# A change to a kernel

A Trainium2 kernel in raw Bass. Each change is traced through the code before it is run; then its result is given, and at the end why.

## The inputs

From the reference program:

~~~python
D_MODEL = 1024
BATCH = 1
SEQ = 1024
DEPTH = 1
CTX_LEN = 256
GRID_W = 64
D_MIX = D_MODEL
D_CONV = D_MIX // 2
D_RWKV = D_MIX - D_CONV
RWKV_HEAD = 64
RWKV_HEADS = D_RWKV // RWKV_HEAD
W_LORA = 64
A_LORA = 64
G_LORA = 128
N_DIR = 2
D_FF = ((8 * D_MODEL // 3 + 127) // 128) * 128
PROJ = 3 * D_CONV + 3 * D_RWKV + W_LORA + A_LORA + G_LORA
RMS_EPS = 1e-6
GN_EPS = 64e-5
DECAY_SCALE = math.exp(-0.5)
HEAD_DIM = 64
FOX_HEADS = 8
SB_HEADS = 4
POOL_GROUPS = 4
POOL_WINDOWS = (2, 4, 8, 16)
POOL_GROUP_DIM = 64
FOX_W = FOX_HEADS * HEAD_DIM
SB_W = SB_HEADS * HEAD_DIM
POOL_W = POOL_GROUPS * POOL_GROUP_DIM
D_MIX_2 = FOX_W + POOL_W + SB_W
Q_BLOCK = 128
EPS = 1e-6
NEG = -1e30
IN_SPLITS = (
    FOX_W, FOX_W, FOX_W, FOX_W,
    FOX_HEADS,
    POOL_W, POOL_W,
    SB_W, SB_W, SB_W, SB_W,
)
D_IN = sum(IN_SPLITS)
_drawn_inputs = setup_inputs
def setup_inputs(seed=0):
    out = dict(first_inputs(seed))
    for name, value in second_inputs(seed + 1).items():
        if name != "x":
            out[name + "_2"] = value
    return out
def setup_inputs(seed=0):
    import zlib
    import numpy as np
    out = dict(_drawn_inputs(seed))
    spreads = {}
    factors = {'ctx': 8.0,
     'c_ctx': 8.0,
     'ada_b': 3.484,
     'rw_w0': 2.736,
     'rw_w_up': 7.157,
     'rw_k_k': 8.0,
     'rw_k_a': 7.414,
     'rw_ln_g': 4.995,
     'rw_ln_b': 8.0,
     'ffn_conv_b': 8.0,
     'norm_g_2': 5.069,
     'q_norm_g_2': 8.0,
     'k_norm_g_2': 8.0,
     'pool_scale_2': 8.0}
    for name, (base, spread) in spreads.items():
        noise = np.random.default_rng([zlib.crc32(name.encode()), seed]).standard_normal(out[name].shape)
        drawn = base * np.exp(spread * noise) if base else spread * noise
        out[name] = __import__('jax').numpy.asarray(drawn.astype(out[name].dtype))
    for name, factor in factors.items():
        out[name] = (out[name] * factor).astype(out[name].dtype)
    return out
~~~

## The kernel

This version passes the check below. Parts that the changes do not touch are left out, as marked.

~~~python
import numpy as np
import concourse.bass as bass
import concourse.mybir as mybir
from contextlib import ExitStack
F32 = mybir.dt.float32
F32R = mybir.dt.float32r
BF16 = mybir.dt.bfloat16
ALU = mybir.AluOpType
ACT = mybir.ActivationFunctionType
P = 128
D = 1024
KD = D // P
SEQ, CTX = 1024, 256
TOK = CTX + SEQ
HEAD = 64
CH = 512
PAIRS = CH // P
NFF = 22
GRID_W = 64
GRID_H = SEQ // GRID_W
C = 64
NCTX, NSEQ = CTX // C, SEQ // C
STEPS = NCTX + NSEQ
SLOTS = STEPS + NCTX
DECAY_SCALE = float(np.exp(-0.5))
RMS_EPS, GN_EPS = 1e-6, 64e-5
BANK = 512
# ... lines 28 to 36 left out
CONS = {}
# ... lines 38 to 42 left out
NCON, NKEPT = _at, CONS["tri"][0]
# ... lines 44 to 65 left out
def product(nc, out, w_hi, w_lo, x_hi, x_lo, nk, cols):
    for k in range(nk):
        for n, (w, x) in enumerate(((w_hi, x_hi), (w_hi, x_lo), (w_lo, x_hi))):
            last = nc.tensor.matmul(out, w[:, k, :], x[:, k, cols], start=(k == 0 and n == 0),
                                    stop=(k == nk - 1 and n == 2))
    return last
def projections(nc, d, t):
# ... lines 73 to 77 left out
    JOBS = [(g, x) for g in range(3) for x in range(2)]
    NJ = len(JOBS)
# ... lines 80 to 93 left out
    TILES = [(("w", 0), None, 0), (("g", 0), None, 1), (("v", 0), None, 2), (("k", 0), ("w", 0), 0), (("r", 0), ("g", 0), 1)]
    slot = {name: s for name, _, s in TILES}
# ... lines 96 to 107 left out
    before = {name: old for name, old, _ in TILES}
# ... lines 109 to 116 left out
    with ExitStack() as st:
        sem = Sems(nc, st, "b_")
        sb = lambda n, s, dt=F32: st.enter_context(nc.sbuf_tensor("b_" + n, s, dt))
        raw = t["raw_in"]
# ... lines 121 to 130 left out
        r, k, v, kk, wa = (tmp[:, i] for i in range(5))
# ... lines 132 to 135 left out
        ops = flat[:, 0:8 * BANK].rearrange("p (s n a c) -> p s n a c", s=2, a=4, c=C)
        th = flat[:, 8 * BANK:12 * BANK].rearrange("p (s a c) -> p s a c", s=2, a=2)
        cum, pinv, kd = (flat[:, (12 + 2 * i) * BANK:(14 + 2 * i) * BANK].rearrange("p (s c) -> p s c", s=2) for i in range(3))
# ... lines 139 to 151 left out
        pre = [[t["h_spare"][:, x, :, P * i:P * (i + 1)] for i in range(2)] for x in range(2)]
        block_bank = (ps[PS_HEADS], ps[PS_NORM])
        quarter = lambda h, b: slice(HEAD * h + HEAD // 2 * b, HEAD * h + HEAD // 2 * (b + 1))
        conv_w, k_k, r_k, k_a = t["v_conv_a_w"], t["v_k_k"], t["v_r_k"], t["v_k_a"]
        cols = lambda g: slice(GROUPS[g][0], GROUPS[g][0] + GROUPS[g][1])
        seq = lambda g: slice(BANK * (g - 1), BANK * g)
        width = lambda g: GROUPS[g][1]
        job = lambda m, j: m * NJ + (j + 1)
        block = st.enter_context(nc.Block())
        @block.sync
        def _(sp):
            def load_w(name):
                i = tile_no[name]
                sp.wait_ge(sem("lo"), i)
                sp.dma_start(raw, d["w1"][i]).then_inc(sem("raw"), 16)
            def store_job(m, j):
                g, x = JOBS[j]
# ... lines 169 to 176 stand in the diff
            def store_vt(m):
                sp.wait_ge(sem("vt"), m * 3 + 3)
                for c in range(2):
                    for h in range(2):
                        rows, heads = slice(C * c, C * c + C), slice(HEAD * h, HEAD * h + HEAD)
                        for s0, n in ((0, STEPS), (STEPS, NCTX)):
                            dst = d["vts"][s0:s0 + n, heads, m, :].rearrange("(j c) s v -> c s j v", c=2)[c]
                            sp.dma_start(dst, vt[rows, 0:n // 2, heads]).then_inc(sem("vt_stored"), 16)
            def store_conv(c):
                sp.wait_ge(sem("read_d"), dve_read[("cb", c, 2)])
                sp.dma_start(d["mixd"][:, c], y).then_inc(sem("conv_stored"), 16)
            def load_lora(m):
                if m:
                    sp.wait_ge(sem("p_lora"), m * NJ)
# ... lines 191 to 213 left out
            sp.dma_start(d["sgs"], sq[:, 0:SEQ]).then_inc(sem("sg_stored"), 16)
# ... lines 215 to 235 left out
                load_w(("v", n + 1) if n + 1 < PAIRS else ("cx", n))
                store_vt(n)
                store_conv(c)
            m = PAIRS - 1
# ... lines 240 to 246 stand in the diff
                    sp.dma_start(pre[x][i], d["ops"][x, :, slot:slot + 2, :, C:3 * C].rearrange("p j q z -> p (j q) z")).then_inc(sem(f"pre{x}{i}"), 16)
            store_job(m, 2)
            store_bonus(m)
            store_job(m, 3)
            store_job(m, 4)
            for i in range(2):
                for x in range(2):
                    sp.wait_ge(sem(f"raw_blocks{x}"), i + 1)
                    for h in range(2):
                        for b in range(2):
# ... lines 257 to 267 stand in the diff
        @block.tensor
        def _(pe):
            def sums(g):
# ... lines 271 to 289 left out
                        mm = nc.tensor.matmul(modps[:, n, :], mod_rows[:, P * n:P * (n + 1)], t["c_ident"][0:2, 0:2], start=True, stop=True)
# ... lines 291 to 342 left out
                                 stop=True).then_inc(sem("p_norms"), 1)
            def scan_blocks(x, i):
                pe.wait_ge(sem(f"pre{x}{i}"), 16)
# ... lines 346 to 359 stand in the diff
            for g in (1, 2):
                dense("w", 0, g)
                dense("g", 0, g)
# ... lines 363 to 424 left out
        def _(act):
# ... lines 426 to 429 left out
                act.wait_ge(sem("raw"), 16 * (i + 1))
# ... lines 431 to 451 left out
                        act.wait_ge(sem("made"), job(m, 2 * g + 1))
# ... lines 453 to 474 left out
                    act.wait_ge(sem("made"), job(m, j - 2))
# ... lines 476 to 481 left out
                act.wait_ge(sem("cum"), job(m, j))
# ... lines 483 to 529 left out
            for x, g in (("w", 0), ("w", 1), ("g", 1), ("w", 2), ("g", 2)):
                src = there(x, 0, g)
# ... lines 532 to 615 left out
        def _(pool):
# ... lines 617 to 625 left out
            def parts(m, j):
                g, x = JOBS[j]
                s, n = j % 2, width(g)
                pool.wait_ge(sem("cum"), job(m, j))
                TT(th[:, s, 0, 0:n], cum[:, s, 0:n], th[:, s, 0, 0:n], ALU.subtract).then_inc(sem("cex"), 1)
                pool.wait_ge(sem("kk"), m * 3 + (g + 1))
# ... lines 632 to 673 left out
        def _(dve):
# ... lines 675 to 691 left out
            def sums(m, j):
# ... lines 693 to 695 left out
                flat = [cum[:, s, 0:n], t["c_reset"][:, x, 0:n], th[:, s, 0, 0:n]]
                out, reset, data = flat if x == 0 else [a[:, ::-1] for a in flat]
                nc.vector.tensor_tensor_scan(out, reset, data, 0.0, ALU.mult, ALU.add).then_inc(sem("cum"), 1)
                TS(kd[:, s, 0:n], th[:, s, 1, 0:n], k_a[:, m:m + 1], ka1[:, m:m + 1], ALU.mult, ALU.add).then_inc(sem("km"), 1)
            def products(m, j):
                g, x = JOBS[j]
                s, (at, n) = j % 2, GROUPS[g]
# ... lines 703 to 720 stand in the diff
                    dve.wait_ge(sem("made"), job(n - 1, 2 * g + 1))
                elif g == 0:
                    dve.wait_ge(sem("sg_stored"), 16)
                TS(kk[:, cols(g)], k[:, cols(g)], k_k[:, n:n + 1], None, ALU.mult).then_inc(sem("kk_raw"), 1)
                dve.wait_ge(sem("kk_raw"), n * 3 + (g + 1))
                TT(sq[:, cols(g)], kk[:, cols(g)], kk[:, cols(g)], ALU.mult).then_inc(sem("sq"), 1)
            def normed(n, g):
# ... lines 728 to 732 left out
                TT(kk[:, cols(g)], kk[:, cols(g)], rn[:, cols(g)], ALU.mult).then_inc(sem("kk"), 1)
# ... lines 734 to 883 left out
def scan(nc, d, t):
    DIRS, HEADS = range(2), range(2)
    ROWS = [slice(HEAD * h, HEAD * h + HEAD) for h in HEADS]
# ... lines 887 to 893 stand in the diff
        ring = lambda n, s, many: [[sb(f"{n}{x}{i}", s) for i in range(many)] for x in DIRS]
        hc = sb("hc", [P, KD // 2, 2, SEQ], F32R)
        op_ring = ring("op", [P, PAIRS, 4 * C], 3)
        op = [[slot[:].rearrange("p q (a c) -> p a q c", a=4) for slot in op_ring[x]] for x in DIRS]
        bk = ring("bk", [P, PAIRS, 2, C], 2)
        y = sb("y", [P, PAIRS, SEQ])
        with ExitStack() as early:
            pre_ring = [[early.enter_context(nc.sbuf_tensor(f"c_pre{x}{i}", [P, 2, PAIRS, 2 * C], F32)) for i in range(2)] for x in DIRS]
# ... lines 902 to 904 left out
        vz = ring("vz", [P, 2, PAIRS, C], 3)
        lm = ring("lm", [P, 2, PAIRS, 2, C], 2)
        ud = ring("ud", [P, BATCH, PAIRS, C], 2)
        td = ring("td", [P, BATCH, PAIRS, C], 2)
        sc = ring("sc", [P, PAIRS, C], 2)
        yd, = zip(*ring("yd", [P, PAIRS, HB], 1))
        gg, = zip(*ring("gg", [P, PAIRS, C], 1))
        s1, = zip(*ring("s1", [P, PAIRS, C], 1))
        pre = [[slot[:].rearrange("p j q (a c) -> p a j q c", a=2) for slot in pre_ring[x]] for x in DIRS]
        raw, = zip(*ring("raw", [P, BATCH, PAIRS, C], 1))
        nb = sb("nb", [P, HB * (HB + 1)])
        ui = sb("ui", [P, HB * (HB + 1)])
        ti = sb("ti", [P, HB, HB])
        mul = sb("mul", [P, 2048])
        wi = sb("wi", [P, HB // 2 * HB // 2])
        bank = [[st.enter_context(nc.psum_tensor(f"c_ps{x}{n}", [P, BANK], F32)) for n in range(4)] for x in DIRS]
        S = lambda name, x: sem(f"{name}{x}")
        half = lambda ap, w=0: ap[:, PAIRS * C * w:PAIRS * C * (w + 1)].rearrange("p (q c) -> p q c", q=PAIRS)
        quad = lambda ap: ap[:].rearrange("p (q w c) -> p q w c", q=PAIRS, w=2)
        first = lambda ap: ap[:, 0:PAIRS * HB].rearrange("p (q c) -> p q c", q=PAIRS)
        z_out = lambda x, h: half(bank[x][2 + h], 1)
        slot_of = lambda x, s: (s, SLOTS - 1 - s)[x]
# ... lines 927 to 933 stand in the diff
        pres = {s: 2 * ((s + 10) // BATCH) + (s + 10) % BATCH for s in range(STEPS)
                if (s + 10) % BATCH < 2 and (s + 10) // BATCH < NBATCH}
        block = st.enter_context(nc.Block())
        @block.sync
        def _(sp):
            def wait(name, x, value):
                if value > 0:
                    sp.wait_ge(S(name, x), value)
            def load(x, u):
                slot = slot_of(x, u)
# ... lines 944 to 950 stand in the diff
                done = sem(f"w1_raw{n}") if n < 3 else t["ahead"](f"w1_{n}")
                sp.dma_start(w1_raw[:, n % 2], d["w_out"][n // 2][:, n % 2, 0:KD // 2]).then_inc(done, 16)
            def load_conv():
                for k in range(KD // 2):
                    sp.dma_start(hc[:, k, 1].bitcast(F32), d["mixd"][:, k]).then_inc(sem(f"hc{k}"), 16)
            def load_pre(i):
                for x in DIRS:
                    wait("p_pre", x, i - 3)
                    slot = min(slot_of(x, 2 * i), slot_of(x, 2 * i + 1))
                    sp.dma_start(pre_ring[x][i % 2][:].rearrange("p j q z -> p (j q) z"),
                                 d["ops"][x, :, slot:slot + 2, :, C:3 * C].rearrange("p j q z -> p (j q) z")).then_inc(S(f"pre{i % 2}_", x), 16)
            def store_raw(T):
                for x in DIRS:
                    wait("raw", x, 2 * T)
# ... lines 965 to 968 left out
            def load_blocks(T):
                if T:
                    sp.wait_ge(sem("pb"), 128 * T)
                    sp.wait_ge(sem("w_last"), T)
                sp.dma_start(nb[:, 0:HB * HB], d["pb"][T].rearrange("x h b n r c -> (x h b n) (r c)")).then_inc(sem("nb"), 16)
            def store_blocks(T):
                sp.wait_ge(sem("ui"), T + 1)
                sp.dma_start(d["ub"][T].rearrange("x h b n r c -> (x h b n) (r c)"), ui[:, 0:HB * HB]).then_inc(sem("ub"), 16)
                sp.wait_ge(sem("ti"), T + 1)
                sp.dma_start(d["tb"][T].rearrange("x h b n r c -> (x h b n) (r c)"), ti[:].rearrange("p r c -> p (r c)")).then_inc(sem("tb"), 16)
            def load_inverse(T):
                def of_diag(x, src):
                    for h in HEADS:
                        for b in range(2):
                            sp.dma_start(ud[x][T % 2][quarter(h, b), :, :, cols32(b)].rearrange("p j q c -> p (j q) c"),
# ... lines 984 to 990 stand in the diff
                sp.wait_ge(sem("ub"), 16 * (T + 1))
                of_level(1, d["ub"])
                of_diag(0, d["ub"])
                sp.wait_ge(sem("tb"), 16 * (T + 1))
                of_level(0, d["tb"])
                of_diag(1, d["tb"])
            def step(s):
                for x in DIRS:
                    if s + 2 < STEPS:
# ... lines 1000 to 1011 left out
                if s == 11:
                    for x in DIRS:
                        wait("p_pre", x, 2 * NBATCH - 2)
# ... lines 1015 to 1019 left out
                if s in pres:
                    if pres[s] % 2:
                        store_raw(pres[s] // 2)
                    if pres[s] + 2 < 2 * NBATCH:
                        load_pre(pres[s] + 2)
            load_blocks(0)
            for x in DIRS:
                load(x, 0)
            load_pre(2)
# ... lines 1029 to 1034 stand in the diff
            load_blocks(1)
            sp.wait_ge(sem("clear"), 1)
            store_blocks(0)
            load_inverse(0)
            load_pre(6)
            load_pre(7)
            for s in range(STEPS):
# ... lines 1042 to 1079 stand in the diff
                wait(f"inv{u // BATCH % 2}_", x, 96 * (u // BATCH // 2 + 1))
                j = place(x, u)
# ... lines 1082 to 1089 stand in the diff
                j = place(x, u)
                for q in range(PAIRS):
                    for h in HEADS:
# ... lines 1093 to 1165 stand in the diff
                if more:
                    both_dirs(last_u, u)
        @block.scalar
        def _(act):
            def wait(name, x, value):
                if value > 0:
                    act.wait_ge(S(name, x), value)
            def copy(out, src, scale=1.0):
                return nc.scalar.activation(out, src, ACT.Copy, scale=scale)
            def blocks(x, i):
                wait("p_pre", x, i - 1)
                if i >= 4:
                    act.wait_ge(sem("pb"), 128 * (i // 2 - 1))
                j = i % 2 * 2
                copy(raw[x][:, j:j + 2].rearrange("p j q c -> p (j q c)"), bank[x][3][:]).then_inc(S("raw", x), 1)
            def token_major(x, u):
                wait("p_bk", x, u + 1)
                copy(bk[x][u % 2][:].rearrange("p q h c -> p (q h c)"), bank[x][0][:]).then_inc(S("bk", x), 1)
            def level_y(x, u):
                wait("p_yd", x, u + 1)
                copy(yd[x][:], first(bank[x][0])).then_inc(S("yd", x), 1)
            def last_u(x, u):
                wait("p_u", x, u + 1)
                for h in HEADS:
                    a = copy(ud[x][u // BATCH % 2][quarter(h, x), place(x, u), :, cols32(1 - x)],
                             first(bank[x][3])[quarter(h, x)], -1.0)
                a.then_inc(S("u", x), 1)
            def chain_g(x, s):
                wait("p_g", x, s + 1)
                copy(gg[x][:], half(bank[x][2])).then_inc(S("gg", x), 1)
# ... lines 1196 to 1202 stand in the diff
                copy(y[:, :, tokens(x, s)], half(bank[x][2], 1)).then_inc(S("yo", x), 1)
            def both_dirs(part, *a):
                for x in DIRS:
                    part(x, *a)
            both_dirs(token_major, 0)
            for i in (2, 3, 4, 5):
                both_dirs(blocks, i)
            both_dirs(level_y, 0)
            both_dirs(last_u, 0)
            for s in range(STEPS):
                u, more = s + 1, s + 1 < STEPS
                if more:
# ... lines 1215 to 1226 left out
        def _(dve):
            TT, TS, STT = nc.vector.tensor_tensor, nc.vector.tensor_scalar, nc.vector.scalar_tensor_tensor
            def wait(name, x, value):
                if value > 0:
                    dve.wait_ge(S(name, x), value)
            def chain_y(x, s):
                wait("p_y", x, s + 1 - NCTX)
                wait("yo", 1 - x, 2 * MET - 1 - s - NCTX + 1)
                part = y[:, :, tokens(x, s)]
                TT(part, part, half(bank[x][2], 1), ALU.add).then_inc(S("yo", x), 1)
# ... lines 1237 to 1239 left out
                tick[0] += 1
                dve.wait_ge(sem("inv_op"), tick[0])
            def triangles(x, u):
                wait("p_lm", x, u + 1)
# ... lines 1244 to 1249 stand in the diff
                TT(sc[x][1 - s % 2][:], s1[x][:], bc(t["pend"][:, x, slot_of(x, s)], 2, C), ALU.mult).then_inc(S("sc", x), 1)
            def tiles(buf, m, row, col):
                n, size = HB // (2 * m), 2 * m * (HB + 1)
                start = row * HB + col
                part = buf[:, 0:n * size].rearrange("p (b z) -> p b z", z=size)
                end = start + m * HB
                if end > size:
                    return buf[:, start:end].rearrange("p (b i c) -> p b i c", b=1, c=HB)[:, :, :, 0:m]
                return part[:, :, start:end].rearrange("p b (i c) -> p b i c", c=HB)[:, :, :, 0:m]
            def dot(out, left, right, negate):
                rows, js, cols = *left.shape[1:], right.shape[2]
# ... lines 1261 to 1263 left out
            def dots(out, left, right, negate):
# ... lines 1265 to 1268 left out
                for j in range(m):
                    last = TT(cube(term(j)), bc(left[:, :, :, j], 3, m), bc(right[:, :, j], 2, m), ALU.mult)
# ... lines 1271 to 1277 left out
            def blocks(T, part):
                m = HB // 2
                w = wi[:].rearrange("p (i k) -> p i k", i=m)
                top, low = slice(0, m // 2), slice(m // 2, m)
                n12, u11, u12, u22 = (tiles(*a)[:, 0] for a in ((nb, m, 0, m), (ui, m, 0, 0), (ui, m, 0, m), (ui, m, m, m)))
                w8 = wi[:, 0:2 * 64].rearrange("p (b i k) -> p b i k", b=2, i=8)
                if part == 0:
                    dve.wait_ge(sem("nb"), 16 * (T + 1))
                    if T:
                        dve.wait_ge(sem("ub"), 16 * T)
                        dve.wait_ge(sem("ti"), T)
                    diag = lambda buf: buf[:, 1:HB * HB:2 * (HB + 1)]
                    done(TS(diag(ui), diag(nb), -1.0, None, ALU.mult))
                    for z in (2, 4):
                        n = HB // (2 * z)
                        flat_w = wi[:, 0:n * z * z]
                        dots(flat_w, tiles(nb, z, 0, z), tiles(ui, z, z, z), True)
                        dots(tiles(ui, z, 0, z), tiles(ui, z, 0, 0), flat_w.rearrange("p (b i k) -> p b i k", b=n, i=z), False)
                    for b in range(2):
                        dot(w8[:, b], tiles(nb, 8, 0, 8)[:, b], tiles(ui, 8, 8, 8)[:, b], False)
                if part == 1:
                    for b in range(2):
                        dot(tiles(ui, 8, 0, 8)[:, b], tiles(ui, 8, 0, 0)[:, b], w8[:, b], True)
                    dot(w[:, :, top], n12[:, :, top], u22[:, top, top], False)
                if part == 2:
                    dot(w[:, :, low], n12, u22[:, :, low], False)
                    dve.sem_inc(sem("w_last"), 1)
                    dot(u12[:, low], u11[:, low, low], w[:, low], True)
                if part == 3:
                    dot(u12[:, top], u11[:, top], w, True)
                    dve.sem_inc(sem("ui"), 1)
# ... lines 1309 to 1323 left out
            for s in range(STEPS):
# ... lines 1325 to 1333 left out
                T, part = (s + 7) // BATCH, (s + 7) % BATCH
# ... lines 1335 to 1337 left out
        def _(pool):
# ... lines 1339 to 1353 left out
def mix_up(nc, d, t):
    G = range(2)
    CONV = KD // 2
    PLAIN = 2
    ROWS = GRID_H // 2
    cols = lambda g: slice(BANK * g, BANK * (g + 1))
    UP_FIRST = [(0, 0), (1, 0), (0, 1), (1, 1)]
    with ExitStack() as st:
        sem = Sems(nc, st, "e_")
        sb = lambda n, s, dt=F32: st.enter_context(nc.sbuf_tensor("e_" + n, s, dt))
# ... lines 1364 to 1373 left out
        raw = sb("raw_up", [P, 2, KD, P])
# ... lines 1375 to 1398 left out
        FIRST = (A11, A12, S1, A22)
        made = lambda slot, i: i + 1 if slot in FIRST else i - PLAIN + 1
# ... lines 1401 to 1426 left out
        def _(sp):
# ... lines 1428 to 1437 left out
            sp.dma_start(sg, d["sgs"]).then_inc(sem("gate_in"), 16)
# ... lines 1439 to 1441 left out
                sp.dma_start(bonus[j], d["mixd"][:, CONV + j]).then_inc(sem(f"bonus_in{j}"), 16)
# ... lines 1443 to 1481 left out
        def _(pe):
# ... lines 1483 to 1613 left out
        def _(act):
# ... lines 1615 to 1654 left out
                act.wait_ge(sem("pre"), KD * g + k + 1)
# ... lines 1656 to 1695 left out
                    act.wait_ge(sem("raw"), 16 * i)
# ... lines 1697 to 1699 left out
                    act.wait_ge(sem("pre"), 2 * KD)
# ... lines 1701 to 1811 left out
                    pool.wait_ge(sem("raw"), 16 * i)
# ... lines 1813 to 1910 left out
                    ).then_inc(sem("pre"), 1)
# ... lines 1912 to 2079 left out
    z_hi, z_lo, z_raw, raw = mem["z_hi"], mem["z_lo"], mem["z_raw"], t["raw_down"]
# ... lines 2081 to 2091 left out
    cols = lambda g: slice(BANK * g, BANK * (g + 1))
# ... lines 2093 to 2103 left out
    grid, acc, act_g, last = t["grid"], t["conv_sum"], mem["gated"], NFF - 1
# ... lines 2105 to 2127 left out
        rows = slice(2 * n, 2 * n + 2)
        sp.dma_start(x[:, rows, cols(g)], d["x1s"][:, rows, cols(g)]).then_inc(sem(f"x_in{g}"), 16)
    def store_x3(sp, g, n):
        rows = slice(2 * n, 2 * n + 2)
# ... lines 2132 to 2324 left out
    TT, STT = nc.vector.tensor_tensor, nc.vector.scalar_tensor_tensor
# ... lines 2326 to 2425 left out
def attention(nc, d, t):
    QT = SEQ // P
    SB, FOX = 2, 4
# ... lines 2429 to 2433 left out
    FF, PX, PG = "ff", ("px0", "px1"), ("pg0", "pg1")
    AHEAD = [(FF, 0), (PX[0], 0), (PG[0], 0), (PX[1], 0), (PG[1], 0)]
    START = [(FF, 0), (PX[0], 0), (FF, 1), (PX[0], 1)]
    TILES = [n for n, _ in AHEAD] + [f"{n}{m}" for m in range(TURNS) for n in "qkvg"]
# ... lines 2438 to 2450 left out
    cols = lambda g: slice(BANK * g, BANK * (g + 1))
    head = lambda h: slice(HEAD * h, HEAD * (h + 1))
    keys = lambda p: P * (p + 1)
    parts = lambda p: [(at, min(keys(p), at + BANK)) for at in range(0, keys(p), BANK)]
# ... lines 2455 to 2461 left out
    with ExitStack() as st:
        sem = Sems(nc, st, "g_")
        sb = lambda n, s, dt=F32: st.enter_context(nc.sbuf_tensor("g_" + n, s, dt))
        x, raw_down = t["x"], t["raw_down"]
        raw = raw_down[:, :, 0:KD]
        w_hi, w_lo = ([t["w_2"][:, :, 2 * P * i + P * a:2 * P * i + P * (a + 1)] for i in range(2)] for a in range(2))
        with nc.sbuf_tensor("g_z_hi", [P, NFF, BANK], F32R) as z_hi:
# ... lines 2469 to 2494 left out
        sc, px = logits, pt[:].rearrange("p x b c -> p x (b c)")
# ... lines 2496 to 2539 left out
                sp.wait_ge(down["sem"](f"w_lo{w}"), down["units"] // 2)
# ... lines 2541 to 2551 left out
            sp.wait_ge(sem("cum"), 1)
# ... lines 2553 to 2593 left out
        def _(pe):
            def bank_free(c):
                if c > 3:
                    pe.wait_ge(sem("read"), c - 3 if c <= NAHEAD else c)
# ... lines 2598 to 2618 left out
                pe.wait_ge(sem("read"), chunk[(f"v{m}", g)] + 1)
# ... lines 2620 to 2636 left out
                    pe.wait_ge(sem("read"), chunk[(f"k{n}", p // 4)] + 1)
# ... lines 2638 to 2649 left out
            def turn_weights(i, h):
# ... lines 2651 to 2655 left out
                src = s2 if n < FOX else sc
# ... lines 2657 to 2683 left out
                    pe.wait_ge(sem("read"), len(CHUNKS))
# ... lines 2685 to 2726 left out
            pe.wait_ge(sem("read"), NAHEAD)
# ... lines 2728 to 2754 left out
        def _(act):
# ... lines 2756 to 2770 left out
            def gate(n, g, dst):
                src = there(n, g)
                A(dst[:, cols(g)], src, ACT.Tanh, scale=0.5)
                A(sq[:, 0, cols(g)], src, ACT.Copy).then_inc(sem("read"), 1)
# ... lines 2775 to 2783 left out
                      ).then_inc(sem("read"), 1)
# ... lines 2785 to 2794 left out
                    A(vt[m % 2][:, 4 * g:4 * g + 4].rearrange("p b c -> p (b c)"), there(f"t{m}", g), ACT.Copy).then_inc(sem("read"), 1)
# ... lines 2796 to 2799 left out
                        act.wait_ge(sem("read"), chunk[(("sq", "sk")[x] + str(m), 1)] + 1)
# ... lines 2801 to 2826 left out
            act.wait_ge(down["sem"]("x3_stored"), 64)
# ... lines 2828 to 2830 left out
            def read_ff(g):
                src = there(FF, g)
# ... lines 2833 to 2835 left out
                A(px[:, j, cols(g)], there(PX[j], g), ACT.Copy).then_inc(sem("read"), 1)
            read_ff(0)
            read_px(0, 0)
            act.wait_ge(down["sem"]("w_lo1"), down["units"] // 2)
# ... lines 2840 to 2845 left out
            act.wait_ge(sem("read"), 3)
# ... lines 2847 to 2887 left out
        def _(pool):
# ... lines 2889 to 2896 left out
            pool.wait_ge(down["sem"]("w_lo0"), down["units"] // 2)
# ... lines 2898 to 2930 left out
        def _(dve):
# ... lines 2932 to 2935 left out
                dve.wait_ge(sem("read"), chunk[(FF, 1)] + 1)
# ... lines 2937 to 2941 left out
                nc.vector.tensor_tensor_scan(v[0:8], ones(SEQ)[0:8], q[1][0:8], 0.0, ALU.mult, ALU.add).then_inc(sem("cum"), 1)
            def pooled(j):
                x, mean, run = px[:, j], rstd[:, 0], s2[:].rearrange("p x s -> p (x s)")
                dve.wait_ge(sem("read"), chunk[(PX[j], 1)] + 1)
                nc.vector.tensor_tensor_scan(run[:, RIM:RIM + SEQ], ones(SEQ), x, 0.0, ALU.mult, ALU.add).then_inc(sem("run"), 1)
                dve.wait_ge(sem("run"), j + 1)
                for h, win in enumerate(W_POOL[j]):
                    rows = head(h)
# ... lines 2950 to 2958 left out
                dve.wait_ge(sem("read"), chunk[(n, g)] + 1)
# ... lines 2960 to 2966 left out
                    dve.wait_ge(down["sem"]("x3_stored"), 128)
                STT(out=out, in0=halves(pb[1 + j][:]), scalar=half_scale[:, j:j + 1], in1=halves(gs[j][:]), op0=ALU.mult,
                    op1=ALU.mult).then_inc(sem("out"), 1)
            def squared(m, p):
                x, g = p // 2, p % 2
                src = (q, k)[x][m % 2]
                dve.wait_ge(sem("read"), chunk[(f"{AT[p][0]}{m}", g)] + 1)
                dve.wait_ge(sem("silu"), 2 + 2 * m)
                TT(sq[:, x, cols(g)], src[:, cols(g)], src[:, cols(g)], ALU.mult).then_inc(sem(f"squared{x}"), 1)
            def normed(m, p):
# ... lines 2977 to 2981 left out
                src = (q, k)[x][m % 2][:, cols(g)]
# ... lines 2983 to 3093 left out
            add_part(PARTS - 2)
            add_part(PARTS - 1)
            for f in range(PARTS):
                add_final(f)
# ... lines 3098 to 3104 stand in the diff
def program(nc):
    d = {n: nc.dram_tensor(n, s, F32, kind="ExternalInput").ap() for n, s in DRAM_IN.items()}
    d.update({n: nc.dram_tensor(n, s, F32, kind="Internal").ap() for n, s in SCRATCH.items()})
    d["out"] = nc.dram_tensor("out", [KD, P, SEQ], F32, kind="ExternalOutput").ap()
    with ExitStack() as whole:
        ahead = Sems(nc, whole, "ahead_")
        keep = lambda st, n, s, dt=F32, **k: st.enter_context(nc.sbuf_tensor(n, s, dt, **k))[:]
# ... lines 3112 to 3121 left out
        with ExitStack() as mixer:
            t["con_mixer"] = keep(mixer, "con_mixer", [P, NCON - NKEPT], side="right")
            tri, reset = (t["con_mixer"][:, CONS[n][0] - NKEPT:sum(CONS[n]) - NKEPT] for n in ("tri", "reset"))
# ... lines 3125 to 3160 left out
def constants():
    row, col = np.arange(P)[:, None], np.arange(P)[None, :]
    s, u = (np.arange(P) % C)[:, None], np.arange(C)[None, :]
    tri = lambda keep: keep.astype(np.float32)
# ... lines 3165 to 3171 stand in the diff
    parts["invcount"] = (1.0 / np.minimum(np.arange(16)[None, None, :] + 1, win)).reshape(P, 32)
    parts["invwin"] = (1.0 / win).reshape(P, 2)
    return np.concatenate([parts[n].astype(np.float32) for n in CONS], 1)
def kernel(**a):
    import concourse.bacc as bacc
    from concourse.bass_utils import run_bass_kernel_spmd
    a = {n: np.asarray(x) for n, x in a.items()}
# ... lines 3179 to 3188 left out
    vec = {"norm1_g": column(a["norm1_g"][0]), "norm2_g": column(a["norm2_g"][0]), "final_g": column(a["final_g"]),
# ... lines 3190 to 3194 left out
           "qg": np.tile(a["q_norm_g_2"][0], 2)[:, None], "kg": np.tile(a["k_norm_g_2"][0], 2)[:, None],
# ... lines 3196 to 3201 left out
    FF = 28
# ... lines 3203 to 3224 left out
~~~

## The check

Each version is built for the chip and then run in the instruction-level simulator with its race detector on. The run must end, and the outputs must be finite and agree with the reference within bounds. A version can fail by a data race, a semaphore race, a deadlock, NaN or inf, wrong values, a read of memory that it has not written, or a refusal by the build. The simulator fills memory that was never written with NaN and refuses most reads of bytes that still belong to an earlier tile.

## Change 1, to the kernel above

~~~diff
--- before.py
+++ after.py
@@ -169,8 +169,9 @@
                 at, n = GROUPS[g]
                 s0 = at // C if g or x == 0 else STEPS
                 sp.wait_ge(sem("made"), job(m, j))
-                sp.dma_start(d["ops"][x, :, s0:s0 + n // C, m],
-                             ops[:, j % 2, 0:n // C].rearrange("p s a c -> p s (a c)")).then_inc(sem(f"ops_stored{j % 2}"), 16)
+                for to, rows in (((slice(0, P), slice(0, P)),) if x == 0 else ((slice(0, HEAD), slice(HEAD, P)), (slice(HEAD, P), slice(0, HEAD)))):
+                    sp.dma_start(d["ops"][x, to, s0:s0 + n // C, m],
+                                 ops[rows, j % 2, 0:n // C].rearrange("p s a c -> p s (a c)")).then_inc(sem(f"ops_stored{j % 2}"), 16)
             def store_bonus(m):
                 sp.wait_ge(sem("bonus"), m * 2 + 2)
                 sp.dma_start(d["mixd"][:, m + PAIRS], rkk).then_inc(sem("bonus_stored"), 16)
@@ -240,7 +241,7 @@
             load_w(("cb", m))
             sp.wait_ge(sem("chunk"), chunk[("k", m, 0)] + 1)
             for j in range(2):
-                sp.wait_ge(sem(f"ops_stored{j}"), 16 * (NJ // 2 * m + 1))
+                sp.wait_ge(sem(f"ops_stored{j}"), 16 * (1 + j) * (NJ // 2 * m + 1))
             for i in range(2):
                 for x in range(2):
                     slot = 2 * i if x == 0 else SLOTS - 2 - 2 * i
@@ -257,11 +258,13 @@
                             sp.dma_start(d["pb"][0, x, h, b, 2 * PAIRS * i:2 * PAIRS * (i + 1)].rearrange("n r c -> r n c"),
                                          pre[x][i][quarter(h, b), :, C // 2 * b:C // 2 * (b + 1)]).then_inc(sem("pb"), 16)
             store_job(m, 5)
+            sp.dma_start(d["pends"], t["pend"][:, 1, NCTX:SLOTS]).then_inc(sem("pend"), 16)
             store_conv(m)
             sp.wait_ge(sem("pb"), 256)
+            sp.wait_ge(sem("pend"), 16)
             sp.wait_ge(sem("sg_stored"), 16)
             for j in range(2):
-                sp.wait_ge(sem(f"ops_stored{j}"), 16 * NJ // 2 * PAIRS)
+                sp.wait_ge(sem(f"ops_stored{j}"), 16 * (1 + j) * NJ // 2 * PAIRS)
             sp.wait_ge(sem("vt_stored"), 128 * PAIRS)
             sp.wait_ge(sem("bonus_stored"), 16 * PAIRS)
             sp.wait_ge(sem("conv_stored"), 16 * PAIRS)
@@ -346,14 +349,13 @@
                 pe.wait_ge(sem("bonus"), 2 * PAIRS)
                 if i:
                     pe.wait_ge(sem(f"raw_blocks{x}"), i)
-                still, moving = (1, 0) if x == 0 else (0, 1)
                 src = pre[x][i].rearrange("p (j q) (a c) -> p j q a c", j=2, a=2)
                 out = block_bank[x][:].rearrange("p (j q c) -> p j q c", j=2, q=PAIRS)
                 for j in range(2):
                     for q in range(PAIRS):
                         for h in range(2):
-                            rows = slice(HEAD * h, HEAD * (h + 1))
-                            mm = nc.tensor.matmul(out[rows, j, q], src[rows, j, q, still], src[rows, j, q, moving], start=True, stop=True)
+                            rows, of = slice(HEAD * h, HEAD * (h + 1)), slice(HEAD * (h ^ x), HEAD * ((h ^ x) + 1))
+                            mm = nc.tensor.matmul(out[rows, j, q], src[of, j, q, 1], src[of, j, q, 0], start=True, stop=True)
                 mm.then_inc(sem(f"p_blocks{x}"), 1)
             modulations()
             dense("w", 0, 0)
@@ -703,18 +705,18 @@
                 dve.wait_ge(sem("km"), job(m, j))
                 TT(kd[:, s, 0:n], kd[:, s, 0:n], k[:, cols(g)], ALU.mult).then_inc(sem("kd"), 1)
                 if m or j >= 2:
-                    dve.wait_ge(sem(f"ops_stored{j % 2}"), (m * (NJ // 2) + j // 2) * 16)
+                    dve.wait_ge(sem(f"ops_stored{x}"), (m * (NJ // 2) + j // 2) * 16 * (1 + x))
                 dve.wait_ge(sem("powers"), job(m, j))
                 s0 = at // C if g or x == 0 else STEPS
                 TS(t["pend"][:, x, s0:s0 + n // C, m:m + 1], cum[:, s, (C - 1, 0)[x]:n:C].unsqueeze(2), 1.0, None, ALU.mult)
                 made, by_slot = ops[:, s, 0:n // C], lambda ap: ap.rearrange("p (n c) -> p n c", c=C)
-                TT(made[:, :, 0], by_slot(r[:, cols(g)]), by_slot(cum[:, s, 0:n]), ALU.mult)
+                TT(made[:, :, (0, 3)[x]], by_slot(r[:, cols(g)]), by_slot(cum[:, s, 0:n]), ALU.mult)
                 dve.wait_ge(sem("kk"), m * 3 + (g + 1))
-                TT(made[:, :, 1], by_slot(kk[:, cols(g)]), by_slot(th[:, s, 0, 0:n]), ALU.mult)
+                TT(made[:, :, (1, 2)[x]], by_slot(kk[:, cols(g)]), by_slot(th[:, s, 0, 0:n]), ALU.mult)
                 dve.wait_ge(sem("b"), job(m, j))
-                TT(made[:, :, 2], by_slot(th[:, s, 1, 0:n]), by_slot(pinv[:, s, 0:n]), ALU.mult)
+                TT(made[:, :, (2, 1)[x]], by_slot(th[:, s, 1, 0:n]), by_slot(pinv[:, s, 0:n]), ALU.mult)
                 dve.wait_ge(sem("kd"), job(m, j))
-                TT(made[:, :, 3], by_slot(kd[:, s, 0:n]), by_slot(pinv[:, s, 0:n]), ALU.mult).then_inc(sem("made"), 1)
+                TT(made[:, :, (3, 0)[x]], by_slot(kd[:, s, 0:n]), by_slot(pinv[:, s, 0:n]), ALU.mult).then_inc(sem("made"), 1)
             def keys(n, g):
                 dve.wait_ge(sem("read_a"), act_read[("k", n, g)])
                 if n:
@@ -887,7 +889,9 @@
     BATCH = 4
     NBATCH = STEPS // BATCH
     HB = C // 2
-    R, KK, B, K = range(4)
+    R, KK = (0, 3), (1, 2)
+    W_R, W_KK = (0, 1), (1, 0)
+    PAIR_RK, PAIR_BK = (slice(0, 2), slice(2, 4)), (slice(2 * C, 4 * C), slice(0, 2 * C))
     with ExitStack() as st:
         sem = Sems(nc, st, "c_")
         sb = lambda n, s, dt=F32: st.enter_context(nc.sbuf_tensor("c_" + n, s, dt))
@@ -927,7 +931,9 @@
         place = lambda x, u: u // 2 % 2 * 2 + (u % 2, 1 - u % 2)[x]
         quarter = lambda h, b: slice(HEAD * h + HB * b, HEAD * h + HB * (b + 1))
         cols32 = lambda b: slice(HB * b, HB * (b + 1))
-        OF_B, OF_K = ROWS
+        OF_B, OF_K = ROWS, ROWS[::-1]
+        state = lambda x, h: ROWS[h ^ x]
+        level = lambda x: slice(OF_B[x].start + HB * x, OF_B[x].start + HB * (x + 1))
         has_y = lambda s: s >= NCTX
         MET = NCTX + NSEQ // 2
         tokens = lambda x, s: slice(C * (slot_of(x, s) - NCTX), C * (slot_of(x, s) - NCTX + 1))
@@ -944,7 +950,7 @@
                 wait("p_s", x, u - 2)
                 wait("p_y", x, u - 2 - NCTX)
                 sp.dma_start(op_ring[x][u % 3][:], d["ops"][x, :, slot]).then_inc(S(f"loaded{u % 3}_", x), 16)
-                sp.dma_start(vz[x][u % 3][OF_K], d["vts"][slot].rearrange("(h p) q v -> p h (q v)", h=2)).then_inc(S(f"loaded{u % 3}_", x), 16)
+                sp.dma_start(vz[x][u % 3][OF_K[x]], d["vts"][slot].rearrange("(h p) q v -> p h (q v)", h=2)).then_inc(S(f"loaded{u % 3}_", x), 16)
             def load_w1(n):
                 if n >= 2:
                     sp.wait_ge(sem("w1_lo"), n - 1)
@@ -984,7 +990,7 @@
                                          src[T, x, h, b].rearrange("n r c -> r n c")).then_inc(S(f"inv{T % 2}_", x), 16)
                 def of_level(x, src):
                     for h in HEADS:
-                        sp.dma_start(td[x][T % 2][quarter(0, x), :, :, cols32(h)].rearrange("p j q c -> p (j q) c"),
+                        sp.dma_start(td[x][T % 2][level(x), :, :, cols32(h)].rearrange("p j q c -> p (j q) c"),
                                      src[T, x, h, x].rearrange("n r c -> r n c")).then_inc(S(f"inv{T % 2}_", x), 16)
                 for x in DIRS:
                     wait("p_z", x, BATCH * (T - 1))
@@ -1029,6 +1035,8 @@
             load_pre(3)
             for x in DIRS:
                 load(x, 1)
+            for h in HEADS:
+                sp.dma_start(t["pend"][ROWS[h], 1, NCTX:SLOTS], d["pends"][ROWS[1 - h]]).then_inc(sem("pend"), 16)
             load_pre(4)
             load_pre(5)
             store_raw(1)
@@ -1042,38 +1050,35 @@
                 step(s)
         @block.tensor
         def _(pe):
-            def heads(out, *pairs):
-                for q in range(PAIRS):
-                    for n, (still, moving) in enumerate(pairs):
-                        for rows in ROWS:
-                            last = nc.tensor.matmul(out[rows, q], still[rows, q], moving[rows, q],
-                                                    start=(n == 0), stop=(n == len(pairs) - 1))
-                return last
             def wait(name, x, value):
                 if value > 0:
                     pe.wait_ge(S(name, x), value)
-            def blocks(x, i):
-                wait(f"pre{i % 2}_", x, 16 * (i // 2))
-                wait("raw", x, i - 2)
-                still, moving = (1, 0) if x == 0 else (0, 1)
-                src, out = pre[x][i % 2], bank[x][3][:].rearrange("p (j q c) -> p j q c", j=2, q=PAIRS)
+            def blocks(i):
+                for x in DIRS:
+                    wait(f"pre{i % 2}_", x, 16 * (i // 2))
+                    wait("raw", x, i - 2)
+                out = [bank[x][3][:].rearrange("p (j q c) -> p j q c", j=2, q=PAIRS) for x in DIRS]
                 for j in range(2):
-                    mm = heads(out[:, j], (src[:, still, j], src[:, moving, j]))
-                mm.then_inc(S("p_pre", x), 1)
+                    for q in range(PAIRS):
+                        for h, rows in enumerate(ROWS):
+                            mm = [nc.tensor.matmul(out[x][rows, j, q], pre[x][i % 2][state(x, h), 1, j, q], pre[x][i % 2][state(x, h), 0, j, q],
+                                                   start=True, stop=True) for x in DIRS]
+                for x in DIRS:
+                    mm[x].then_inc(S("p_pre", x), 1)
             def token_major(x, u):
                 wait(f"loaded{u % 3}_", x, (u // 3 + 1) * 32)
                 wait("lm", x, 2 * u)
                 wait("yd", x, u)
                 out = bank[x][0][:].rearrange("p (q c) -> p q c", q=PAIRS)
                 for q in range(PAIRS):
-                    mm = nc.tensor.transpose(out[:, q], op_ring[x][u % 3][:, q, B * C:(K + 1) * C], t["c_ident"])
+                    mm = nc.tensor.transpose(out[:, q], op_ring[x][u % 3][:, q, PAIR_BK[x]], t["c_ident"])
                 mm.then_inc(S("p_bk", x), 1)
             def triangles(x, u):
                 wait("bk", x, u + 1)
                 for q in range(PAIRS):
-                    for h, rows in enumerate(ROWS):
-                        mm = nc.tensor.matmul(quad(bank[x][h])[:, q], op_ring[x][u % 3][rows, q, B * C:(K + 1) * C], op[x][u % 3][rows, R:B, q],
-                                              start=True, stop=True)
+                    for h in HEADS:
+                        mm = nc.tensor.matmul(quad(bank[x][h])[:, q], op_ring[x][u % 3][state(x, h), q, PAIR_BK[x]],
+                                              op[x][u % 3][state(x, h), PAIR_RK[x], q], start=True, stop=True)
                 mm.then_inc(S("p_lm", x), 1)
             def level_y(x, u):
                 wait("lm", x, 2 * u + 2)
@@ -1082,8 +1087,8 @@
                 for q in range(PAIRS):
                     for h in HEADS:
                         mm = nc.tensor.matmul(first(bank[x][0])[quarter(h, 1 - x), q],
-                                              lm[x][u % 2][quarter(0, x), h, q, 1, cols32(1 - x)],
-                                              td[x][u // BATCH % 2][quarter(0, x), j, q, cols32(h)], start=True, stop=True)
+                                              lm[x][u % 2][level(x), h, q, W_KK[x], cols32(1 - x)],
+                                              td[x][u // BATCH % 2][level(x), j, q, cols32(h)], start=True, stop=True)
                 mm.then_inc(S("p_yd", x), 1)
             def last_u(x, u):
                 wait("yd", x, u + 1)
@@ -1093,73 +1098,86 @@
                         mm = nc.tensor.matmul(first(bank[x][3])[quarter(h, x), q], yd[x][quarter(h, 1 - x), q],
                                               ud[x][u // BATCH % 2][quarter(h, 1 - x), j, q, cols32(1 - x)], start=True, stop=True)
                 mm.then_inc(S("p_u", x), 1)
-            def chain_g_values(x, s):
-                wait("lm", x, 2 * s + 2)
-                wait("s1", x, s)
-                wait("yo", x, s - NCTX)
+            def chain_g_values(s):
+                for x in DIRS:
+                    wait("lm", x, 2 * s + 2)
+                    wait("s1", x, s)
+                    wait("yo", x, s - NCTX)
                 for q in range(PAIRS):
                     for h, rows in enumerate(ROWS):
-                        mm = nc.tensor.matmul(half(bank[x][2])[rows, q], lm[x][s % 2][OF_K, h, q, 1], vz[x][s % 3][OF_K, h, q],
-                                              start=(q == 0), stop=False)
-                mm.then_inc(S("p_gv", x), 1)
-            def chain_g_state(x, s):
-                wait("p_gv", x, s + 1)
-                wait("sc", x, s + 1)
-                for q in range(PAIRS):
-                    for rows in ROWS:
-                        mm = nc.tensor.matmul(half(bank[x][2])[rows, q], op[x][s % 3][rows, KK, q], sc[x][s % 2][rows, q],
-                                              start=False, stop=(q == PAIRS - 1))
-                mm.then_inc(S("p_g", x), 1)
-            def chain_z(x, s):
-                wait("u", x, s + 1)
-                wait("gg", x, s + 1)
+                        mm = [nc.tensor.matmul(half(bank[x][2])[rows, q], lm[x][s % 2][OF_K[x], h, q, W_KK[x]], vz[x][s % 3][OF_K[x], h, q],
+                                               start=(q == 0), stop=False) for x in DIRS]
+                for x in DIRS:
+                    mm[x].then_inc(S("p_gv", x), 1)
+            def chain_g_state(s):
+                for x in DIRS:
+                    wait("p_gv", x, s + 1)
+                    wait("sc", x, s + 1)
                 for q in range(PAIRS):
                     for h, rows in enumerate(ROWS):
-                        mm = nc.tensor.matmul(z_out(x, h)[OF_B, q], ud[x][s // BATCH % 2][rows, place(x, s), q], gg[x][rows, q], start=True, stop=True)
-                mm.then_inc(S("p_z", x), 1)
+                        mm = [nc.tensor.matmul(half(bank[x][2])[rows, q], op[x][s % 3][state(x, h), KK[x], q], sc[x][s % 2][state(x, h), q],
+                                               start=False, stop=(q == PAIRS - 1)) for x in DIRS]
+                for x in DIRS:
+                    mm[x].then_inc(S("p_g", x), 1)
+            def chain_z(s):
+                for x in DIRS:
+                    wait("u", x, s + 1)
+                    wait("gg", x, s + 1)
+                for q in range(PAIRS):
+                    for h, rows in enumerate(ROWS):
+                        mm = [nc.tensor.matmul(z_out(x, h)[OF_B[x], q], ud[x][s // BATCH % 2][rows, place(x, s), q], gg[x][rows, q],
+                                               start=True, stop=True) for x in DIRS]
+                for x in DIRS:
+                    mm[x].then_inc(S("p_z", x), 1)
             def chain_s(x, s):
                 wait("zc", x, s + 1)
                 for q in range(PAIRS):
-                    for h, rows in enumerate(ROWS):
-                        mm = nc.tensor.matmul(half(bank[x][2])[rows, q], bk[x][s % 2][:, q, h], vz[x][s % 3][:, h, q], start=True, stop=True)
+                    for h in HEADS:
+                        mm = nc.tensor.matmul(half(bank[x][2])[state(x, h), q], bk[x][s % 2][:, q, h ^ x], vz[x][s % 3][:, h, q], start=True, stop=True)
                 mm.then_inc(S("p_s", x), 1)
-            def chain_y(x, s):
-                wait("s1", x, s + 1)
-                out = half(bank[x][2], 1)
-                for q in range(PAIRS):
-                    for rows in ROWS:
-                        nc.tensor.matmul(out[rows, q], sc[x][s % 2][rows, q], op[x][s % 3][rows, R, q], start=(q == 0), stop=False)
+            def chain_y(s):
+                for x in DIRS:
+                    wait("s1", x, s + 1)
+                out = [half(bank[x][2], 1) for x in DIRS]
                 for q in range(PAIRS):
                     for h, rows in enumerate(ROWS):
-                        mm = nc.tensor.matmul(out[rows, q], vz[x][s % 3][:, h, q], lm[x][s % 2][:, h, q, 0], start=False, stop=(q == PAIRS - 1))
-                mm.then_inc(S("p_y", x), 1)
+                        for x in DIRS:
+                            nc.tensor.matmul(out[x][rows, q], sc[x][s % 2][state(x, h), q], op[x][s % 3][state(x, h), R[x], q],
+                                             start=(q == 0), stop=False)
+                for x in DIRS:
+                    for q in range(PAIRS):
+                        for h, rows in enumerate(ROWS):
+                            mm = nc.tensor.matmul(out[x][rows, q], vz[x][s % 3][:, h, q], lm[x][s % 2][:, h, q, W_R[x]], start=False, stop=(q == PAIRS - 1))
+                    mm.then_inc(S("p_y", x), 1)
             def both_dirs(part, *a):
                 for x in DIRS:
                     part(x, *a)
             both_dirs(token_major, 0)
             both_dirs(triangles, 0)
             for i in (2, 3, 4, 5):
-                both_dirs(blocks, i)
+                blocks(i)
             for x in DIRS:
                 wait("raw", x, 4)
             both_dirs(level_y, 0)
             both_dirs(last_u, 0)
             for s in range(STEPS):
                 u, more = s + 1, s + 1 < STEPS
-                both_dirs(chain_g_values, s)
+                chain_g_values(s)
                 if more:
                     both_dirs(token_major, u)
-                both_dirs(chain_g_state, s)
+                chain_g_state(s)
                 if more:
-                    both_dirs(triangles, u)
-                both_dirs(chain_z, s)
+                    triangles(0, u)
+                chain_z(s)
+                if more:
+                    triangles(1, u)
                 both_dirs(chain_s, s)
                 if s in pres:
-                    both_dirs(blocks, pres[s])
+                    blocks(pres[s])
                 if more:
                     both_dirs(level_y, u)
                 if has_y(s):
-                    both_dirs(chain_y, s)
+                    chain_y(s)
                 if s in pres:
                     for x in DIRS:
                         wait("raw", x, pres[s] - 1)
@@ -1196,7 +1214,7 @@
             def chain_z(x, s):
                 wait("p_z", x, s + 1)
                 for h in HEADS:
-                    a = copy(vz[x][s % 3][OF_B, h], z_out(x, h)[OF_B], -1.0)
+                    a = copy(vz[x][s % 3][OF_B[x], h], z_out(x, h)[OF_B[x]], -1.0)
                 a.then_inc(S("zc", x), 1)
             def chain_y(x, s):
                 wait("p_y", x, s + 1 - NCTX)
@@ -1244,6 +1262,8 @@
                 for h in HEADS:
                     TT(lm[x][u % 2][:, h], quad(bank[x][h]), bc(t["c_tri"][:, x], 1, PAIRS), ALU.mult).then_inc(S("lm", x), 1)
             def chain_s(x, s):
+                if s == 0 and x == 1:
+                    dve.wait_ge(sem("pend"), 32)
                 wait("p_s", x, s + 1)
                 TT(s1[x][:], sc[x][s % 2][:], half(bank[x][2]), ALU.add).then_inc(S("s1", x), 1)
                 wait("s1", x, s + 1)
@@ -3098,7 +3118,7 @@
 DRAM_IN = {"vecs": [P, NVEC], "consts": [P, NCON], "xT": [P, KD, SEQ], "ctxT": [P, KD, CTX], "ada": [KD, P, 16 * P], "ada_rows": [32, P, D], "c_in": [1, D],
            "w1": [26, P, KD, P], "lora": [PAIRS, P, 2, P], "g_up": [P, CH], "w_out": [4, P, 2, KD, P],
            "w_ffn": [NFF, P, 2, KD, P], "w_down": [KD, P, NFF, P], "w2": [38, P, KD, P], "w_pool": [4, HEAD, HEAD],}
-SCRATCH = {"ops": [2, P, SLOTS, PAIRS, 4 * C], "vts": [SLOTS, P, PAIRS, C], "mixd": [P, KD, SEQ], "sgs": [P, SEQ],
+SCRATCH = {"ops": [2, P, SLOTS, PAIRS, 4 * C], "vts": [SLOTS, P, PAIRS, C], "mixd": [P, KD, SEQ], "sgs": [P, SEQ], "pends": [P, STEPS, PAIRS],
            "zs": [NFF, P, SEQ], "x1s": [P, KD, SEQ], "x3s": [P, KD, SEQ], "mix2": [2, P, KD, SEQ], "cums": [8, SEQ],
            "pb": [STEPS // 4, 2, 2, 2, 4 * PAIRS, C // 2, C // 2], "ub": [STEPS // 4, 2, 2, 2, 4 * PAIRS, C // 2, C // 2],
            "tb": [STEPS // 4, 2, 2, 2, 4 * PAIRS, C // 2, C // 2]}
@@ -3165,7 +3185,7 @@
     parts = {"ident": np.eye(P), "ones": np.ones((P, P)), "headones": tri(row // HEAD == col // HEAD),
              "negcausal": -1e30 * tri(col > row), "negstrict": -1e30 * tri(col >= row)}
     before = [s < u, s > u]
-    parts["tri"] = np.concatenate([tri(m) for b in before for m in (b | (s == u), b)], 1)
+    parts["tri"] = np.concatenate([tri(m) for x, b in enumerate(before) for m in ((b | (s == u), b), (b, b | (s == u)))[x]], 1)
     first = np.tile(np.arange(C), BANK // C)[None, :]
     parts["reset"] = np.concatenate([np.repeat(tri(first != e), P, 0) for e in (0, C - 1)], 1)
     win = np.array([[2] * HEAD + [4] * HEAD, [8] * HEAD + [16] * HEAD]).T[:, :, None]
~~~

### Trace

1. The hunks, in order.
 - `store_job`: x = 1 is stored with two half-partition DMAs, swapping partition halves in `d["ops"]`; `ops_stored1` gets 32 per job.
 - SP, before the `pre` load: `ops_stored{j}` target is scaled by `1 + j`.
 - SP tail: new store `d["pends"]`, semaphore `pend`; final `ops_stored` targets are scaled.
 - `scan_blocks`: operands are taken from swapped rows for x = 1.
 - `products`: x = 1 `ops` planes become K, B, KK, R.
 - `scan` constants: `R`, `KK`, `W_R`, `W_KK`, `PAIR_RK`, `PAIR_BK`, `OF_B`, `OF_K`, `state`, `level`.
 - SP in scan: `vz` rows, `td` rows, two `pend` reloads.
 - Tensor queue: new operands; the two directions are interleaved; `triangles(1, u)` moves after `chain_z`.
 - ACT `chain_z` rows, DVE wait on `pend`, scratch `pends`, `tri` order.

2. `ops_stored`. `JOBS` gives j = 2g + x, so j % 2 = x, with three jobs per x and m. The DVE waits `(m*3 + j//2)*16*(1+x)`. For m = 0, j = 3 that is 32: both halves of job 1. For m = 3, j = 5 it is 11·32 = 352, the eleven earlier x = 1 jobs. Could a later store fill the count? The next x = 1 store needs `made` from the job that is waiting, so none is in flight. The `pre` wait is 16·10 and 32·10. Jobs (3, 2) and (3, 3) are stored after it, so all ten are whole. The last wait is 32·6//2·4 = 384 = 12·32. These agree.

3. The swapped store. The tuple's parentheses balance; `to` 0:64 takes `rows` 64:128 and the reverse. Both sides are [64, n//C, 256], with partitions in dim 0. Together they cover all 128 DRAM rows of the slots stored, so none of those rows stays unwritten.

4. Planes. For x = 1 index 3 is r·cum, 2 is KK, 1 is B, 0 is K. The `C:3*C` load brings KK, B for x = 0 and B, KK for x = 1. The old stationary/moving pairs were B/KK and KK/B. The new `src[of, j, q, 1]` and `src[of, j, q, 0]` give B/KK and KK/B. The product is unchanged. `of` is ROWS[h ^ x], where head h now lies, and the output stays at ROWS[h], so `pb` keeps head order.

5. Is a stationary operand at 64 with output at 0 legal? The Trainium skill's TensorE page takes the row position from the operands and the column position from the output, independently. Both operands share `of`. In one bank, x = 1 writes quadrants 0–1 from row tile 64 and quadrants 2–3 from row tile 0; each quadrant has one row tile, so no bank × quadrant is shared between row tiles.

6. `pend`. All x = 1 slots used are `slot_of(1, s) = 23 - s`, that is 23 down to 4, exactly `NCTX:SLOTS`, 20 slots, matching `pends` [P, 20, 4]. The store follows `store_job(m, 5)`, which waits `made` ≥ 24. Is the `pend` write covered? It is issued on DVE before the TT with that increment, as are the first three planes of `made`, with two DVE waits and several instructions between; the VectorE queue is strict FIFO and the increment fires when that TT completes, so it covers the earlier write. The later product follows four ops on. Closed.

7. Reload. SP waits `pend` ≥ 16 in projections before its block ends, so DRAM is written before `d["pends"][ROWS[1 - h]]` is read. The two reloads write disjoint halves and add 32. DVE waits 32 at s = 0, x = 1, before the first `bc(t["pend"][:, x, ...])` for x = 1. The x = 0 part is untouched. The projection's `pend` semaphore is under `b_`, scan's under `c_`.

8. Triangles. x = 1 stationary is columns 0:2C (K, B), so `lm` rows are K at 0:64, B at 64:128. Then `OF_K[1]` = ROWS[0] and `OF_B[1]` = ROWS[1] are right. Moving planes 2:4 are KK, R, so w = 0 is KK and w = 1 is R; `W_KK[1]` = 0, `W_R[1]` = 1. The `tri` tuple for x = 1 becomes (strict, inclusive): KK strict, R inclusive, as before under the new order. Its row index is mod C, so the row swap does not affect it.

9. State. `bk` columns are the operand's partitions, so for x = 1 column half h ^ 1 is head h; `bk[:, q, h ^ x]` is head h. Its rows are K, B, and `vz` holds v at 0:64 and -z at 64:128: they match. Output goes to `state(x, h)`, so `sc` and `s1` live swapped, matching the swapped `pend`. `chain_g_state` pairs op and `sc` at the same rows with `KK[1]` = 2; `chain_y` uses `R[1]` = 3. Outputs are at ROWS[h], so `gg` and `y` stay in head order, as does `ud`.

10. `level`. x = 0 is 0:32, x = 1 is 96:128, the second half of B rows. `td` is loaded into the same rows, with six DMAs per direction per T, so `inv` stays at 96. Is a start at 96 legal? The TensorE page lists 0/32/64/96, and `last_u` already takes an operand at `quarter(1, 1)`.

11. Interleaving and PSUM. `chain_g_values` waits `lm`, `s1`, `yo` for both directions first; the start at q = 0 clears each bank[x][2] quadrant once per h. For x = 1 it writes both quadrants from row tile 0, then `chain_g_state` uses tile 64 for h = 0: the `p_gv` wait separates them. `chain_z` waits `gg` for both, so bank 2's half 0 has been read. Its h = 0 and h = 1 outputs lie in banks 2 and 3. `chain_y` waits `s1` for both, so DVE's read of bank 2 is over; its second phase takes all 128 rows and accumulates where the first phase set the bits. Increments sit on each direction's last matmul.

12. `blocks(i)` for i = 2: raw wait 0; i = 3: raw 1, the copy of i = 2. In the loop it follows both `chain_s`, each after `zc`, so bank 3's z half has been read. The last use is the same. `heads` has no call left on this queue.

13. Deadlock. `triangles(1, u)` now follows `chain_z(s)`, which needs `u` and `gg` only, made on ACT from `p_u` and `p_g`. `token_major` and `chain_g` on ACT need no DVE result from the new triangles. Then `chain_s` needs `zc`. Waits on both directions could only close a cycle if DVE handled x = 0's `p_y` before x = 1's `chain_s`; the DVE loop order is left out and is not guessed at. `chain_g_state(s)` needs `sc` s + 1, from the step before. For `yo` at s = 12 the other direction's target is 8, already reached at s = 11. No cycle shows.

14. ACT's `chain_z` copies OF_B[x] to OF_B[x], the rows the matmul wrote, and `vz`'s two halves have separate writers: DMA for `OF_K[x]`, ACT for `OF_B[x]`. No unwritten byte is read.

15. Weighing. No fault was found. The riskiest access is the swapped `pend` for x = 1, closed by `dve.wait_ge(sem("pend"), 32)`, with `sp.wait_ge(sem("pend"), 16)` before the DRAM read. What remains is the omitted DVE order and any omitted user of the renamed constants. The forecast is a pass.

Verdict before the run: it passes the check (chance of passing: 85 in 100).

### Result

The version passed the check. It also gave the right result on a Trainium2 chip.

## Why change 1 passed

A near version read memory that it had not written, or went out of bounds:

~~~text
RuntimeError: Attempt to read data for sbuf tensor pend (id: 13) accessed memory that's partially uninitialized
~~~

From that version to this one:

~~~diff
--- before.py
+++ after.py
@@ -259,5 +259,5 @@
                                          pre[x][i][quarter(h, b), :, C // 2 * b:C // 2 * (b + 1)]).then_inc(sem("pb"), 16)
             store_job(m, 5)
-            sp.dma_start(d["pends"], t["pend"][:, 1]).then_inc(sem("pend"), 16)
+            sp.dma_start(d["pends"], t["pend"][:, 1, NCTX:SLOTS]).then_inc(sem("pend"), 16)
             store_conv(m)
             sp.wait_ge(sem("pb"), 256)
@@ -1037,5 +1037,5 @@
                 load(x, 1)
             for h in HEADS:
-                sp.dma_start(t["pend"][ROWS[h], 1], d["pends"][ROWS[1 - h]]).then_inc(sem("pend"), 16)
+                sp.dma_start(t["pend"][ROWS[h], 1, NCTX:SLOTS], d["pends"][ROWS[1 - h]]).then_inc(sem("pend"), 16)
             load_pre(4)
             load_pre(5)
@@ -3119,5 +3119,5 @@
            "w1": [26, P, KD, P], "lora": [PAIRS, P, 2, P], "g_up": [P, CH], "w_out": [4, P, 2, KD, P],
            "w_ffn": [NFF, P, 2, KD, P], "w_down": [KD, P, NFF, P], "w2": [38, P, KD, P], "w_pool": [4, HEAD, HEAD],}
-SCRATCH = {"ops": [2, P, SLOTS, PAIRS, 4 * C], "vts": [SLOTS, P, PAIRS, C], "mixd": [P, KD, SEQ], "sgs": [P, SEQ], "pends": [P, SLOTS, PAIRS],
+SCRATCH = {"ops": [2, P, SLOTS, PAIRS, 4 * C], "vts": [SLOTS, P, PAIRS, C], "mixd": [P, KD, SEQ], "sgs": [P, SEQ], "pends": [P, STEPS, PAIRS],
            "zs": [NFF, P, SEQ], "x1s": [P, KD, SEQ], "x3s": [P, KD, SEQ], "mix2": [2, P, KD, SEQ], "cums": [8, SEQ],
            "pb": [STEPS // 4, 2, 2, 2, 4 * PAIRS, C // 2, C // 2], "ub": [STEPS // 4, 2, 2, 2, 4 * PAIRS, C // 2, C // 2],
~~~

The place most likely to break is the round trip of `t["pend"]` for x = 1 through `d["pends"]`. In `products`, x = 1 writes from `s0 = at // C if g or x == 0 else STEPS`, so its context goes to slots 20 to 23 instead of 0 to 3, and the sequence to 4 to 19 (`GROUPS` is left out; 1024 tokens make 16 slots). Slots 0 to 3 of `t["pend"][:, 1]` get no write. The scan needs none of them, since `SLOTS - 1 - s` runs from 23 to 4.

The near version stored `t["pend"][:, 1]`, all 24 slots. Its message, "accessed memory that's partially uninitialized" on `pend`, is that store: it alone of the lines that differ reads `pend` in SBUF, as the reload only writes it. `NCTX:SLOTS` cuts the store to the 20 written slots. The scratch shape became `STEPS` to match, and the reload uses the same range.

The deciding rule, that a DMA may read only written bytes, comes from the message. Order is kept by `sp.wait_ge(sem("pend"), 16)` after the store and `dve.wait_ge(sem("pend"), 32)` before the first x = 1 use. The swap of planes, rows and mask order is consistent throughout, as the correct values on the chip confirm.

The trace in hindsight. The forecast was right. Step 6 decided it with "23 down to 4", the slots the scan reads; it did not derive the slots written from `s0`. False words there: "two DVE waits between"; three stand between the `pend` write and the increment of `made`: `kk`, `b` and `kd`. Step 13 says a cycle could "only" come from DVE order; ACT taking `chain_z` of x = 0 before `gg` of x = 1 would also close one, because `chain_z` on the tensor queue now waits for both. Step 13 rested on the left-out ACT and DVE loops; the pass settles that no such cycle exists in this version. Step 11's "both quadrants" should read both 64-row halves, which are four 32-partition quadrants; its conclusion stands. The other recounts hold: 352, 384, 96, and 8 for `yo`.

To carry over. When a change copies a buffer whole that was until then used slot by slot, work out which slots each direction writes and limit the copy, its scratch shape and its reload to those.
